# A change to a kernel

A Trainium2 kernel in raw Bass. Each change is traced through the code before it is run; then its result is given, and at the end why.

## The inputs

From the reference program:

~~~python
D_MODEL = 1024
BATCH = 1
SEQ = 128
DEPTH = 2
DEC_BATCH = 1
DEC_SEQ = 512
PAST_LEN = 128
GRID_W = 64
HEAD_DIM = 64
DA_HEADS = 4
DA_WIDTH = DA_HEADS * 2 * HEAD_DIM
NA_HEADS = 8
NA_WIDTH = NA_HEADS * HEAD_DIM
NA_ROWS_MAX = 8
NA_COLS = 16
NA_QUERY_COLS = 16
IN_COLS = 3 * DA_WIDTH + 3 * NA_WIDTH + 2 * D_MODEL
ROPE_BASE = 10000.0
ROPE_PAIRS = HEAD_DIM // 4
QUERY_BLOCK = 128
N_EXPERTS = 16
N_GROUPS = 4
EXPERTS_PER_GROUP = N_EXPERTS // N_GROUPS
TOP_K = 2
D_EXPERT = 256
N_MOD = 6
EPS = 1e-6
kernel_name = "hybrid_diffattn_natten_moe_dit_step"
~~~

The reference program's inputs, by name, type and shape:

~~~text
x_prompt: float32 [1, 128, 1024]
x_sample: float32 [1, 512, 1024]
cache_da_k: float32 [1, 2, 2, 4, 128, 64]
cache_da_v: float32 [1, 2, 4, 128, 128]
cache_na_k: float32 [1, 2, 8, 128, 64]
cache_na_v: float32 [1, 2, 8, 128, 64]
c: float32 [1, 1024]
c_ctx: float32 [1024]
w_mod: float32 [2, 1024, 6144]
b_mod: float32 [2, 6144]
g_norm1: float32 [2, 1024]
g_norm2: float32 [2, 1024]
w_in: float32 [2, 1024, 5120]
g_q_da: float32 [2, 64]
g_k_da: float32 [2, 64]
g_q_na: float32 [2, 64]
g_k_na: float32 [2, 64]
lam_q1: float32 [2, 64]
lam_k1: float32 [2, 64]
lam_q2: float32 [2, 64]
lam_k2: float32 [2, 64]
g_subln: float32 [2, 128]
rpb: float32 [2, 8, 15, 31]
w_br_a: float32 [2, 512, 1024]
w_br_b: float32 [2, 512, 1024]
w_out: float32 [2, 1024, 1024]
w_router: float32 [1024, 16]
b_router: float32 [16]
w_gate: float32 [2, 16, 1024, 256]
w_up: float32 [2, 16, 1024, 256]
w_down: float32 [2, 16, 256, 1024]
~~~

## The kernel

This version passes the check below. Parts that the changes do not touch are left out, as marked.

~~~python
from contextlib import ExitStack
from itertools import count
import numpy as np
import concourse.bass as bass
from concourse import mybir
ALU = mybir.AluOpType
ACT = mybir.ActivationFunctionType
F32, F32R, BF16, F16, I32 = (mybir.dt.float32, mybir.dt.float32r, mybir.dt.bfloat16, mybir.dt.float16,
                              mybir.dt.int32)
AX = mybir.AxisListType
P = 128
D = 1024
DEPTH = 2
NT = 5
KC = D // P
# ... lines 16 to 44 left out
MOE_TILES = N_FULL + N_PAIR
# ... lines 46 to 97 left out
def program(nc, w_stream, w_gu, w_dn, x_in, c_cols, params, b_mod2, vecs, g_norm2, da_kc, da_vc, na_kc, na_vc, na_bias,
# ... lines 99 to 101 left out
    with ctx:
        ring_base = (nc.sbuf_base + 63) // 64 * 64
        top = [ring_base]
        def at(name, shape, dt, kb=None):
            size = int(np.prod(shape[1:])) * (2 if dt == BF16 else 4)
            if kb is None:
                off = top[0]
                top[0] += (size + 31) // 32 * 32
            else:
                off = area + int(kb * 1024)
                assert int(kb * 1024) + size <= AREA_KB * 1024, name
            return nc.alloc_sbuf_tensor_at(name, shape, dt, offset=off)
# ... lines 114 to 124 left out
        xg1 = nc.alloc_sbuf_tensor_at("xg1", [P, D], F32, offset=oh_off)
        dn_b1 = nc.alloc_sbuf_tensor_at("dn_b1", [P, D], F32, offset=oh_off + 4096)
# ... lines 127 to 130 left out
        def in_lo(name, shape, dt, kb):
            return nc.alloc_sbuf_tensor_at(name, shape, dt, offset=hT_lo_off + int(kb * 1024))
        xT = in_lo("xT", [P, KC, P], F32, 0)
        silu_g = in_lo("silu_g", [P, D_EXP], F32, 16)
        hid = in_lo("hid", [P, D_EXP], F32, 17)
        hidT = in_lo("hidT", [P, 2, P], F32, 18)
        ident = at("ident", [P, P], F32)
# ... lines 138 to 149 left out
        ysb1 = nc.alloc_sbuf_tensor_at("ysb1", [P, D], F32, offset=junk_off)
# ... lines 151 to 206 left out
        lam_p = at("lam_p", [P, 2 * HD], F32, 93)
        tri_f = at("tri_f", [P, P], F32, 48)
        x = at("x", [P, NT, D], F32, 0)
        gt = at("gt", [P, 2, D], F32, 20)
        Y1 = [at(f"y1_{t}", [P, D], F32, kb) for t, kb in enumerate((36, 74, 78, 82, 86))]
        Y2 = [at(f"y2_{t}", [P, D], F32, 50 + 4 * t) for t in range(NT)]
        G = at("G", [P, 2, D], F32, 40)
        sh = at("sh", [P, 2, D], F32, 48)
        gn = at("gn", [P, D], F32, 56)
        hrow = at("hrow", [P, NT, D], F32, 60)
        h2T = [at(f"h2T{i}", [P, KC, P], F32, kb) for i, kb in enumerate((56, 84))]
        qT = at("qT", [P, 4, NT * P], F32, 0)
        kT = at("kT", [P, 4, NKEYS], F32, 10)
        v = at("v", [P, 6, 512], F32, 22)
        v_sh = at("v_sh", [P, 3, 512], F32, 34)
        o_a = at("o_a", [P, NT, 512], F32, 40)
        stg = at("stg", [P, 2, NT, 512], F32, 50)
        sq = at("sq", [P, 2, 512], F32, 70)
        rt1 = at("rt1", [P, 512], F32, 74)
        rt2 = at("rt2", [P, 512], F32, 76)
        e_da = at("e_da", [P, 2, 2, 640], F32, 74)
        a_da = at("a_da", [P, 2, 640], F32, 84)
        pT = at("pT", [P, 2, 5, P], F32, 89)
        oTb_hi = at("oTb_hi", [P, 4, NT * P], F32R, 50)
        oTb_lo = at("oTb_lo", [P, 4, NT * P], F32R, 60)
        bias_na = at("bias_na", [P, 2, 2, WKEYS], F32, 74)
        s_na = at("s_na", [P, 2, WKEYS], F32, 80)
        e_na = at("e_na", [P, 2, WKEYS], F32, 83)
        p_na = at("p_na", [P, 2, WKEYS], F32, 86)
        pT_na = at("pT_na", [P, 2, 3, P], F32, 89)
        oTa_hi = at("oTa_hi", [P, 4, NT * P], F32R, 0)
        oTa_lo = at("oTa_lo", [P, 4, NT * P], F32R, 10)
        sg = [at(f"sg{i}", [P, NT, 512], F32, kb) for i, kb in enumerate((20, 30, 40))]
        mixed = at("mixed", [P, NT, D], F32, 70)
        tmp = at("tmp", [P, 2, 512], F32, 90)
        def in_hi(name, shape, dt, kb):
            return nc.alloc_sbuf_tensor_at(name, shape, dt, offset=hT_off + int(kb * 1024))
        raw_p = ([in_hi(f"raw_p{n}", [P, 2, 512], F32, 4 * n) for n in range(5)]
                 + [in_lo(f"raw_p{5 + n}", [P, 2, 512], F32, 4 * n) for n in range(5)]
                 + [at(f"raw_p{10 + n}", [P, 2, 512], F32, kb) for n, kb in enumerate((20, 24, 28, 32, 40, 44))])
        raw_h = [raw_m] + [[at(f"raw_h{2 * b + i}", [P, 2, 512], F32, kb) for i, kb in enumerate(kbs)]
                           for b, kbs in ((1, (28, 32)), (2, (36, 80)))]
        raw_h += raw_h[0:3] + [[in_lo(f"raw_h{2 * b + i}", [P, 2, 512], F32, kb) for i, kb in enumerate(kbs)]
                               for b, kbs in ((6, (0, 4)), (7, (12, 16)))]
        pair_d = in_hi("pair_d", [P, NT * N_GRP, 4, 4], F32, 16)
        one_p = in_hi("one_p", [P, 2 * NT, P], F16, 17.25)
        def in_junk(name, shape, dt, kb):
            return nc.alloc_sbuf_tensor_at(name, shape, dt, offset=junk_off + int(kb * 1024))
        one_t = in_junk("one_t", [P, 2 * NT, MOE_TILES], F16, 0)
        tok_t = in_junk("tok_t", [P, 2 * NT, MOE_TILES], F16, 0.5)
        cand12 = in_junk("cand12", [P, 2, NT, N_EXP], F32, 1)
        w_part = in_junk("w_part", [P, 3, 2 * NT], F16, 1.625)
        row_t = in_junk("row_t", [P, 2 * NT, MOE_TILES], F16, 1)
        w_rest = in_junk("w_rest", [P, 2 * NT], F32, 1.75)
        w_tab = [in_hi("w_tab0", [P, 2 * NT, MOE_TILES], F16, 16), in_hi("w_tab1", [P, 2 * NT, MOE_TILES], F16, 16.5),
                 in_junk("w_tab2", [P, 2 * NT, MOE_TILES], F16, 0.5)]
        for s in range(MU):
            raw.append(nc.alloc_sbuf_tensor_at(f"raw{SLOTS + s}", [P, 2, 512], F32, offset=hi_off[s]))
        pair_gu = [[at("gu_a0", [P, KC * 512], F32, 60), at("gu_b0", [P, KC * 512], F32, 76)],
                   [at("gu_a1", [P, KC * 512], F32, 28), at("gu_b1", [P, KC * 512], F32, 44)]]
# ... lines 267 to 273 stand in the diff
        h2_d = nc.dram_tensor("h2_d", [NT * P, D], F32, kind="Internal").ap()
        sg_d = nc.dram_tensor("sg_d", [len(GATES), NT, P, 512], F32, kind="Internal").ap()
        ye_d = nc.dram_tensor("ye_d", [2 * NT * P, D], F32, kind="Internal").ap()
        ps = ctx.enter_context(nc.psum_tensor("ps", [P, 8, 512], F32))
        ps_flat = ps[:].rearrange("p b n -> p (b n)")
        class Signal:
            def __init__(self, name, n, m=0, unit=1, start=0):
                self.sem, self.name, self.n, self.m, self.unit, self.start = sem(name), name, n, m, unit, start
                self.layer = (n + m * MOE_TILES) * unit
            def at(self, l, k, i=None):
                val = l * self.layer + ((k + 1) * self.unit + self.start)
                return val if i is None else val + self.n * self.unit + i * (self.m * self.unit)
        W_USES = [SLOT_USES[s] if s < SLOTS else 0 for s in range(MSLOTS)]
        loaded = [Signal(f"w_loaded{s}", W_USES[s] + FULL_USES, 0, 16) for s in range(MSLOTS)]
        is_hi = Signal("w_hi", len(SPLITS))
        is_lo = Signal("w_lo", len(SPLITS))
        used = [Signal(f"w_used{s}", W_USES[s] + FULL_USES, 0, 1, 1) for s in range(MSLOTS)]
        gu_loaded = [Signal(f"pair_gu_loaded{b}", N_PAIR, 0, 16) for b in range(2)]
        dn_loaded = [Signal(f"pair_dn_loaded{b}", 2 * N_PAIR, 0, 16) for b in range(2)]
        gu_used = Signal("pair_gu_used", N_PAIR)
        dn_used = Signal("pair_dn_used", N_PAIR)
        s_const = sem("const_loaded")
        s_x = sem("x_loaded")
        s_zero = sem("zeros_ready")
        s_cact = sem("silu_c")
        s_cond = sem("cond_loaded")
        p_loaded = [sem(f"p_loaded{i}") for i in range(KC // 2)]
        p_used = sem("p_used")
        s_tri = sem("tri_cast")
        s_modini = sem("mod_bias")
        dve_chain = Signal("dve_chain", 0)
        act_chain = Signal("act_chain", ACT_CHAIN)
        m_loaded = [Signal(f"m_loaded{i}", 2 * KC, 0, 16) for i in range(2)]
        m_used = [Signal(f"m_used{i}", 2 * KC, 0, 1, 1) for i in range(2)]
        h_uses = [len(range(b, KC, 3)) for b in range(3)]
        h_loaded = [Signal(f"h_loaded{b}", h_uses[b], 0, 32) for b in range(3)]
        h_used = [Signal(f"h_used{b}", h_uses[b]) for b in range(3)]
        vec_loaded = Signal("vec_loaded", 1, 0, 16)
        mt_done = Signal("mt_done", 1)
        mt_ready = Signal("mt_ready", 1)
        nr_ready = Signal("nr_ready", NT)
        xn_ready = Signal("xn_ready", NT)
        hx_done = Signal("hx_done", 2 * NT)
        hf_act = Signal("hf_act", NT)
        hf_dve = Signal("hf_dve", NT)
        h_hi = Signal("h_hi", 2 * NT)
        h_lo = Signal("h_lo", 2 * NT)
        root_in = Signal("root_in", 2 * NT)
        root_out = Signal("root_out", 2 * NT)
        ws_done = Signal("ws_done", 1)
        ws_parts = Signal("ws_parts", 1)
        ws_ready = Signal("ws_ready", 1)
        gate_done = Signal("gate_done", len(GATES) * (NT - 1))
        sg_ready = Signal("sg_ready", N_GATES)
        sg_stored = [Signal(f"sg_stored{b}", N_GATES // 2, 0, 16) for b in range(2)]
        sg_loaded = [Signal(f"sg_loaded{i}", 1, 0, 16) for i in range(len(BRANCHES))]
        modrow_ready = Signal("modrow_ready", MOD_GROUPS)
        mod_stored = Signal("mod_stored", 2 * (MOD_GROUPS - 1), 0, 16)
        par_loaded = Signal("par_loaded", 1, 0, 16)
        nmod_loaded = Signal("norm_mod_loaded", 3, 0, 16)
        shift_loaded = Signal("shift_loaded", 2, 0, 16)
        gate_loaded = Signal("gate_loaded", 4, 0, 16)
        lam_sum = Signal("lam_sum", 1)
        lam_exp = Signal("lam_exp", 1)
        xsq_done = Signal("xsq_done", 3 * NT)
        rs_in = Signal("rs_in", 5)
        rs_out = Signal("rs_out", 5)
        h_ready = Signal("h_ready", NT)
        x_spilled = Signal("x_spilled", 1, 0, 16)
        x_back = Signal("x_back", 1, 0, 16)
        tr_done = Signal("tr_done", len(TR))
        tr_act = Signal("tr_act", len(TR))
        tr_dve = Signal("tr_dve", len(TR_SPLIT_NO))
        pj_done = Signal("pj_done", (NT - 1) * len(PJ))
        pj_act = Signal("pj_act", NT * len(PJ_ACT))
        pj_dve = Signal("pj_dve", NT * len(PJ_DVE))
        sum_ready = Signal("sum_ready", 4 * NT)
        qk_ready = Signal("qk_ready", 4 * NT)
        ctx_k = Signal("ctx_k", 2, 0, 16)
        ctx_v = Signal("ctx_v", 2, 0, 16)
        kv_out = Signal("kv_out", 4, 0, 16)
        v_shifted = Signal("v_shifted", 2, 0, 16)
        sc_done = Signal("sc_done", 2 * len(DA_UNITS))
        mx_done = Signal("mx_done", 2 * len(DA_UNITS))
        ex_done = Signal("ex_done", 2 * len(DA_UNITS))
        cb_done = Signal("cb_done", len(DA_UNITS))
        av_done = Signal("av_done", NT)
        oc_done = Signal("oc_done", NT)
        oss_done = Signal("oss_done", NT)
        oa_ready = Signal("oa_ready", NT)
        bias_ld = [Signal(f"bias_ld{b}", 8, 0, 16) for b in range(2)]
        nsc_done = Signal("nsc_done", len(NA_UNITS))
        nmx_done = Signal("nmx_done", len(NA_UNITS))
        nex_done = Signal("nex_done", len(NA_UNITS))
        np_done = Signal("np_done", len(NA_UNITS))
        nav_done = Signal("nav_done", NT)
        nob_hi = Signal("nob_hi", NT)
        nob_done = Signal("nob_done", NT)
        mixed_ready = Signal("mixed_ready", NT)
        xu_half = Signal("xu_half", NT)
        xu_done = Signal("xu_done", NT)
        h2_stored = Signal("h2_stored", NT, 0, 16)
        rt_done = Signal("rt_done", NT)
        tanh_done = Signal("tanh_done", 1)
        member_ready = Signal("member_ready", 1)
        pos_done = Signal("pos_done", 1)
        one_ready = Signal("one_ready", 2)
        inv_done = Signal("inv_done", 1)
        inv_ready = Signal("inv_ready", 1)
# ... lines 383 to 389 stand in the diff
        hid_done = Signal("hid_done", MOE_TILES)
        ht_done = Signal("ht_done", MOE_TILES)
        ht_act = Signal("ht_act", MOE_TILES)
        y_act = Signal("y_act", MOE_TILES)
        y_dve = Signal("y_dve", MOE_TILES)
        y_stored = [Signal(f"y_stored{b}", half[b], 0, 16) for b in range(2)]
        gathered = [Signal(f"gathered{t}", 2, 0, 16) for t in range(NT)]
        x_ready = Signal("x_ready", NT)
        def mslot(e, s):
            return MU * (e % 2) + s
        def mload(e, s):
            return W_USES[mslot(e, s)] + e // 2
        def unit_used(l, e, s):
            w = mslot(e, s)
            return used[w].sem, used[w].at(l, mload(e, s))
        def gate_up_done(l, n):
            kind, i = SCHED[n]
            return unit_used(l, i, 3) if kind == "full" else (gu_used.sem, gu_used.at(l, PAIR_AT.index(n)))
        def down_done(l, n):
            kind, i = SCHED[n]
            return unit_used(l, i, 5) if kind == "full" else (dn_used.sem, dn_used.at(l, PAIR_AT.index(n)))
        s_out = sem("out_stored")
        def sums(l, kind, t):
            if t < NT - 1:
                return pj_done.sem, pj_done.at(l, PJ.index(kind) * (NT - 1) + t)
            u = FIRST[kind] + KQ[kind[0]] - 1
            return used[u % SLOTS].sem, used[u % SLOTS].at(l, u // SLOTS)
        def gate_sum(l, g):
            b, t = g // NT, g % NT
            if t < NT - 1:
                return gate_done.sem, gate_done.at(l, b * (NT - 1) + t)
            u = FIRST[GATES[b]] + 3
            return used[u % SLOTS].sem, used[u % SLOTS].at(l, u // SLOTS)
        def sg_stage(g):
            if g < N_GATES // 2:
                return stg[:, g // NT, g % NT, :]
            return sq[:, g % 2, :]
        def col_scale(c, cond):
            return mT[:, c % 4, 2 + c // 4, cond:cond + 1]
        def col_shift(c, cond):
            return mT[:, c % 4, c // 4, cond:cond + 1]
        rows_f = lambda t: Y1[t][:].rearrange("p (a b) -> p a b", b=P)
        gu_rows = w_gu.rearrange("(l e p) n -> l e p n", e=N_EXP, p=P)
        dn_rows = w_dn.rearrange("(l k e p) n -> l k e p n", k=2, e=N_EXP, p=P)
        blk = ctx.enter_context(nc.Block())
        uslot = [u % SLOTS for u in range(NU)]
        GI = lambda c: 0 if c == 0 else 1
        def gain(name, heads=8):
            a, b = PAR[name]
            return par[:, a:b].unsqueeze(1).to_broadcast([P, heads, b - a])
        @blk.sync
        def _(sp):
            for s in range(MSLOTS):
                sp.sem_inc(used[s].sem, 1)
            for i in range(2):
                sp.sem_inc(m_used[i].sem, 1)
            for kc in range(KC):
                for i in range(2):
                    sp.dma_start(raw_p[2 * kc + i][:], w_stream[0, NU + 2 * kc + i]).then_inc(p_loaded[kc // 2], 16)
            for i in range(KC // 2):
                sp.wait_ge(p_loaded[i], 64)
            for l in range(DEPTH):
                def mod_pair(g, p):
                    n = (g - 1) * KC + p
                    if l >= 1 and n == 0:
                        sp.wait_ge(h_used[0].sem, h_used[0].at(l - 1, h_uses[0] - 1))
# ... lines 456 to 459 left out
                def head_pair(p):
                    if l + 1 == DEPTH:
# ... lines 462 to 470 left out
                    if p >= 3:
                        sp.wait_ge(h_used[b].sem, h_used[b].at(l, p // 3 - 1))
                    for i in range(2):
                        sp.dma_start(raw_h[p][i][:], w_stream[l + 1, NU + 2 * p + i]).then_inc(h_loaded[b].sem, 16)
                def load_back(l):
                    for b in range(2):
                        sp.wait_ge(y_stored[b].sem, y_stored[b].at(l, half[b] - 1))
# ... lines 478 to 507 left out
                def weights(j, units):
                    e = sp.value_load(etab[0:1, j:j + 1], min_val=0, max_val=N_EXP - 1)
                    for k in units:
# ... lines 511 to 514 left out
                        src = gu_rows[l, e, :, k * D:(k + 1) * D] if k < 4 else dn_rows[l, k - 4, e]
# ... lines 516 to 520 left out
                sp.wait_ge(xg_loaded[0].sem, xg_loaded[0].at(l, 0))
# ... lines 522 to 527 left out
            load_back(DEPTH - 1)
            for t in range(NT):
                sp.wait_ge(x_ready.sem, x_ready.at(DEPTH - 1, t))
# ... lines 531 to 533 left out
        def _(po):
# ... lines 535 to 537 left out
            def load_par(l):
                po.dma_start(par[:], params[l].partition_broadcast(P)).then_inc(par_loaded.sem, 16)
            load_vecs(0)
            for dst, src in ((ident[:], consts[0]), (tri_f[:], consts[1]),
# ... lines 542 to 545 left out
            load_par(0)
            po.dma_start(mod_d[:, :, :], b_mod2).then_inc(s_modini, 16)
            po.wait_ge(s_modini, 16)
            for l in range(DEPTH):
# ... lines 550 to 557 left out
                def load_vec(dst, which, cond, s):
                    po.dma_start(dst, mod_d[l, cond, which * D:(which + 1) * D].partition_broadcast(P)).then_inc(s.sem, 16)
# ... lines 560 to 573 left out
                po.wait_ge(qk_ready.sem, qk_ready.at(l, NT))
                po.dma_start(dk_out[0, l].rearrange("h m s d -> s (h m) d"),
                             stg[:, 1, 0, :].rearrange("p (a d) -> p a d", d=HD)).then_inc(kv_out.sem, 16)
                store_mod(1)
                po.wait_ge(pj_act.sem, pj_act.at(l, NT * 2))
                po.dma_start(dv_out[0, l].rearrange("h s d -> s h d"),
                             v[:, 5, :].rearrange("p (h d) -> p h d", h=DA_HEADS)).then_inc(kv_out.sem, 16)
                for g in range(N_GATES // 2):
                    store_gate(g)
                po.wait_ge(kv_out.sem, kv_out.at(l, 1))
                po.wait_ge(sc_done.sem, sc_done.at(l, 2 * len(DA_UNITS) - 1))
                po.dma_start(kT[:, :, CTX:CTX + P], na_kc[l]).then_inc(ctx_k.sem, 16)
                po.wait_ge(av_done.sem, av_done.at(l, NT - 1))
                po.dma_start(v[:, 4, :], na_vc[l]).then_inc(ctx_v.sem, 16)
                po.wait_ge(qk_ready.sem, qk_ready.at(l, 3 * NT))
                po.dma_start(nk_out[0, l].rearrange("h s d -> s h d"),
                             stg[:, 1, 0, :].rearrange("p (a d) -> p a d", d=HD)).then_inc(kv_out.sem, 16)
                store_mod(2)
                po.wait_ge(pj_act.sem, pj_act.at(l, NT * 6 - 1))
                po.dma_start(nv_out[0, l].rearrange("h s d -> s h d"),
                             v[:, 5, :].rearrange("p (h d) -> p h d", h=NA_HEADS)).then_inc(kv_out.sem, 16)
                po.dma_start(v_sh[0:64, :, :], v[64:128, 0:3, :]).then_inc(v_shifted.sem, 16)
                po.dma_start(v_sh[64:128, :, :], v[0:64, 1:4, :]).then_inc(v_shifted.sem, 16)
                for j in range(16):
                    if j == 0:
                        po.wait_ge(kv_out.sem, kv_out.at(l, 3))
                    if j < 2:
                        po.wait_ge(qk_ready.sem, qk_ready.at(l, 4 * NT - 1))
                    else:
                        po.wait_ge(nmx_done.sem, nmx_done.at(l, NA_HEADS + 2 * (j - 2) + 1))
                    po.dma_start(bias_na[:, j % 2, :, :], na_bias[l, j]).then_inc(bias_ld[j % 2].sem, 16)
                    if j % 2 == 0:
                        store_gate(N_GATES // 2 + j // 2)
                for g in range(N_GATES - 2, N_GATES):
                    store_gate(g)
                def load_gates(i):
                    po.dma_start(sg[i % 3][:], sg_d[GATE_OF_BRANCH[i]].rearrange("t p n -> p t n")).then_inc(sg_loaded[i].sem, 16)
                po.wait_ge(nav_done.sem, nav_done.at(l, NT - 1))
                for b in range(2):
                    po.wait_ge(sg_stored[b].sem, sg_stored[b].at(l, 7 - b))
                load_gates(0)
                load_gates(1)
                po.wait_ge(tr_done.sem, tr_done.at(l, TR_NO[("o", NT - 1)]))
                for b in range(2):
                    po.wait_ge(sg_stored[b].sem, sg_stored[b].at(l, N_GATES // 2 - 1))
                load_gates(2)
                po.wait_ge(pj_dve.sem, pj_dve.at(l, NT - 1))
                load_gates(3)
                po.wait_ge(mixed_ready.sem, mixed_ready.at(l, NT - 1))
                po.dma_start(x[:], x_spill if l >= 1 else x_in).then_inc(x_back.sem, 16)
                po.wait_ge(mod_stored.sem, mod_stored.at(l, 3))
                for cond in range(2):
                    load_vec(gt[:, cond, :], 2, cond, gate_loaded)
                norm_vecs()
                for t in range(NT):
                    if t == NT - 1:
                        po.wait_ge(xu_done.sem, xu_done.at(l, NT - 1))
                        if l + 1 < DEPTH:
                            load_vecs(l + 1)
# ... lines 633 to 644 stand in the diff
                    for h in range(2):
                        c = 2 * PAIRS[q] + h
                        po.indirect_dma_start(pair_gu[q % 2][h][:], None, w_gu,
                                              bass.IndirectOffsetOnAxis(eidx[:, 0, c:c + 1], 0),
                                              bounds_check=(l + 1) * N_EXP * P - 1, oob_is_err=False
                                              ).then_inc(gu_loaded[q % 2].sem, 16)
                def pair_down(q):
                    if q >= 2:
                        po.wait_ge(dn_used.sem, dn_used.at(l, q - 2))
                    for k in range(2):
                        for h in range(2):
                            c = 2 * PAIRS[q] + h
                            po.indirect_dma_start(pair_dn[q % 2][h][k][:], None, w_dn,
                                                  bass.IndirectOffsetOnAxis(eidx[:, 1 + k, c:c + 1], 0),
                                                  bounds_check=(2 * l + k + 1) * N_EXP * P - 1, oob_is_err=False
                                                  ).then_inc(dn_loaded[q % 2].sem, 16)
                def store_rows(n):
                    po.wait_ge(y_act.sem, y_act.at(l, n))
                    po.wait_ge(y_dve.sem, y_dve.at(l, n))
                    po.indirect_dma_start(ye_d, bass.IndirectOffsetOnAxis(row_i[:, XD_COL[n]:XD_COL[n] + 1], 0),
                                          ysb[n % 2][:], None, bounds_check=2 * NT * P - 1,
                                          oob_is_err=False).then_inc(y_stored[n % 2].sem, 16)
                po.wait_ge(h2_stored.sem, h2_stored.at(l, NT - 1))
                po.wait_ge(inv_ready.sem, inv_ready.at(l, 0))
                rows(0)
                if l + 1 < DEPTH:
# ... lines 671 to 687 stand in the diff
                        store_rows(n - 2)
                    if n - 2 in PAIR_AT[:-2]:
                        pair_down(PAIR_AT.index(n - 2) + 2)
                    if n - 2 == PAIR_AT[-2]:
                        po.wait_ge(dn_used.sem, dn_used.at(l, N_PAIR - 2))
                        for cond in range(2):
                            load_vec(gt[:, cond, :], 5, cond, gate_loaded)
                store_rows(MOE_TILES - 2)
                store_rows(MOE_TILES - 1)
            for s in (kv_out, mod_stored, h2_stored, y_stored[0], y_stored[1], sg_stored[0], sg_stored[1]):
                po.wait_ge(s.sem, s.layer * DEPTH)
            po.wait_ge(x_spilled.sem, x_spilled.layer * (DEPTH - 1))
        @blk.scalar
        def _(act):
            act.dma_start(x[:], x_in).then_inc(s_x, 16)
            act.wait_ge(s_zero, 2)
            act.wait_ge(s_cond, 16)
            act.activation(c_act[:, :, 0:2], c_raw[:], ACT.Silu).then_inc(s_cact, 1)
            for l in range(DEPTH):
                def split_hi(s, n):
                    act.wait_ge(loaded[s].sem, loaded[s].at(l, n))
                    act.activation(hi[s][:], raw[s][:], ACT.Copy).then_inc(is_hi.sem, 1)
                def next_hi(w):
                    act.wait_ge(loaded[w].sem, loaded[w].at(l + 1, 0))
                    act.wait_ge(*unit_used(l, N_FULL - 1, w))
                    act.activation(hi[w][:], raw[w][:], ACT.Copy).then_inc(is_hi.sem, 1)
                def unit_hi(w):
                    split_hi(uslot[w], w // SLOTS)
                def ahead(u):
                    w = u + LOOK
                    if w < NU:
                        unit_hi(w)
                def gate(g):
                    act.wait_ge(*gate_sum(l, g))
                    if g == NT:
                        act.wait_ge(kv_out.sem, kv_out.at(l, 1))
                    if g >= N_GATES // 2 + 2:
                        act.wait_ge(sg_stored[g % 2].sem, sg_stored[g % 2].at(l, g // 2 - 1))
                    act.activation(sg_stage(g), ps[:, 7, :], ACT.Tanh, scale=0.5).then_inc(sg_ready.sem, 1)
                def rs_stage(k):
                    act.wait_ge(rs_in.sem, rs_in.at(l, k))
                    ins = act.activation(rs_0[:], rs_v[:], ACT.Ln)
                    ins.then_inc(act_chain.sem, 1)
                    act.wait_ge(act_chain.sem, act_chain.at(l, k))
                    act.activation(rs_0[:], rs_0[:], ACT.Exp, scale=-0.5).then_inc(rs_out.sem, 1)
                def evac(key, dst, scale=1.0):
                    n = TR_NO[key]
                    act.wait_ge(tr_done.sem, tr_done.at(l, n))
                    cols = dst.shape[1] * dst.shape[2]
                    src = ps[:, 5 + n % 2, 0:cols].rearrange("p (a b) -> p a b", b=P)
                    act.activation(dst, src, ACT.Copy, scale=scale).then_inc(tr_act.sem, 1)
                def square_half(c, t):
                    if c == 0:
                        act.wait_ge(xu_half.sem, xu_half.at(l, t))
                    else:
                        act.wait_ge(xu_done.sem, xu_done.at(l, t))
                    act.wait_ge(xsq_done.sem, xsq_done.at(l, (1 + c) * NT + t - 1))
                    act.activation(junk[:], x[:, t, c * 512:(c + 1) * 512], ACT.Square,
                                   accum_out=ssum[:, 8 * c + t:8 * c + t + 1]).then_inc(xsq_done.sem, 1)
                def mid_root(t):
                    act.wait_ge(root_in.sem, root_in.at(l, NT + t))
                    act.activation(n0[:, t:t + 1], nv[:, t:t + 1], ACT.Sqrt, scale=1.0 / D).then_inc(root_out.sem, 1)
# ... lines 750 to 944 left out
                def x_in_act(n):
                    for j in range(2):
                        act.wait_ge(xt_done.sem, xt_done.at(l, 2 * n + j))
                        act.activation(xT[:, 4 * j:4 * j + 4, :],
                                       ps[:, 5 + j, :].rearrange("p (a b) -> p a b", b=P), ACT.Copy).then_inc(xt_act.sem, 1)
                def ys(n):
# ... lines 951 to 953 left out
                    if n == 0:
                        act.wait_ge(ws_ready.sem, ws_ready.at(l, 0))
# ... lines 956 to 958 left out
                for n in range(MOE_TILES):
# ... lines 960 to 968 left out
                    if after is None and l + 1 < DEPTH:
# ... lines 970 to 972 left out
                if l + 1 < DEPTH:
# ... lines 974 to 977 left out
        def _(dve):
# ... lines 979 to 987 left out
            for l in range(DEPTH):
# ... lines 989 to 1043 left out
                def head_rows(l):
                    if l >= 1:
                        dve.wait_ge(mod_stored.sem, mod_stored.at(l - 1, 3))
                        dve.wait_ge(h_used[(KC - 1) % 3].sem, h_used[(KC - 1) % 3].at(l - 1, (KC - 1) // 3))
# ... lines 1048 to 1059 left out
                def mean_square(t):
                    dve.wait_ge(xsq_done.sem, xsq_done.at(l, t))
                    dve.tensor_scalar(nv[:, t:t + 1], xss[:, t:t + 1], 1.0 / D, EPS, ALU.mult, ALU.add).then_inc(root_in.sem, 1)
                def inverse_root(k, t):
# ... lines 1064 to 1068 left out
                    after(chained(dve.tensor_scalar(nr[:, c], nr[:, c], -0.5 if k == 0 else -0.5 / D, 1.5,
# ... lines 1070 to 1334 left out
                after(chained(dve.tensor_scalar(ssum[:, 0:NT], ssum[:, 0:NT], D * EPS, None, ALU.add)))
# ... lines 1336 to 1425 left out
                def ys(n):
# ... lines 1427 to 1429 left out
                    if n == 0:
                        dve.wait_ge(ws_ready.sem, ws_ready.at(l, 0))
# ... lines 1432 to 1449 left out
                if l + 1 < DEPTH:
                    head_rows(l + 1)
                for n in range(MOE_TILES):
# ... lines 1453 to 1455 left out
                    if n == 0:
                        dve.wait_ge(ws_done.sem, ws_done.at(l, 0))
                        TS(row_i[:], ps[:, 4, 2 * MOE_TILES:3 * MOE_TILES], float(2 * NT * P), None, ALU.add)
                        TS(w_slot[:], ps[:, 4, MOE_TILES:2 * MOE_TILES], 1.0 / W_UNIT, None, ALU.mult).then_inc(ws_ready.sem, 1)
                    if n >= 1:
                        ys(n - 1)
                    if n == 1 and l + 1 < DEPTH:
                        head_vectors(l + 1)
                    if nxt is None and l + 1 < DEPTH:
# ... lines 1465 to 1467 left out
                if l + 1 < DEPTH:
# ... lines 1469 to 1474 left out
        def _(pe):
            def keep_busy(n, bank):
                for _ in range(n):
                    pe.matmul(ps[:, bank, 0:4 * HD], ident[:], rope_c[:].rearrange("p a b -> p (a b)"), start=True, stop=True)
            def head_rows_in(l, t):
# ... lines 1480 to 1483 left out
                for j in range(2):
                    for q in range(4):
                        c = 4 * j + q
                        ins = pe.transpose(ps[:, 5 + j, q * P:(q + 1) * P], Y1[t][:, c * P:(c + 1) * P], ident[:])
# ... lines 1488 to 1501 left out
            def head_columns(l):
                pe.wait_ge(modrow_ready.sem, modrow_ready.at(l, 0))
                for j in range(4):
                    ins = pe.transpose(ps[:, 1, j * P:(j + 1) * P], modrow[:, j * P:(j + 1) * P], ident[:])
# ... lines 1506 to 1510 left out
            for l in range(DEPTH):
# ... lines 1512 to 1525 left out
                def head_pair(p):
                    if l + 1 == DEPTH:
# ... lines 1528 to 1537 left out
                    ins.then_inc(h_used[b].sem, 1)
                def fill_pair(p, n):
                    head_pair(p)
                    if l + 1 == DEPTH:
                        keep_busy(n, 1)
                def transposes(key, srcs):
# ... lines 1544 to 1550 left out
                    for j, src in enumerate(srcs):
                        ins = pe.transpose(ps[:, 5 + n % 2, j * P:(j + 1) * P], src, ident[:])
# ... lines 1553 to 1766 left out
                        transposes(("m", t, j), blocks(mixed[:, t, 512 * j:512 * j + 512]))
                def m_behind(t):
                    if t >= 1:
                        m_transposes(t - 1)
                def m_split(k, t):
                    if k > 0:
                        return
                    pe.wait_ge(tr_dve.sem, tr_dve.at(l, TR_SPLIT_NO[("m", t, 1)]))
                project(BRANCHES[0], oTb_hi, oTb_lo, before_tile=o_transposes)
                pe.wait_ge(tr_dve.sem, tr_dve.at(l, TR_SPLIT_NO[("o", NT - 1)]))
                project(BRANCHES[1], oTa_hi, oTa_lo)
                project(BRANCHES[2], oTb_hi, oTb_lo)
                project_by_tile(BRANCHES[3], oTa_hi, oTa_lo, m_behind)
                m_transposes(NT - 1)
                def router(t):
                    if t == 0:
                        pe.wait_ge(pj_dve.sem, pj_dve.at(l, PJ_DVE.index(("w_out", 1)) * NT))
                    pe.wait_ge(tr_act.sem, tr_act.at(l, TR_NO[("h2", t, 1)]))
                    for k in range(KC):
                        ins = pe.matmul(ps[:, 0, t * N_EXP:(t + 1) * N_EXP], h2T[t % 2][:, k, :], wr[:, k, :],
                                        start=(k == 0), stop=(k == KC - 1))
                    ins.then_inc(rt_done.sem, 1)
                def h2_transposes(t):
                    pe.wait_ge(h_ready.sem, h_ready.at(l, t))
                    for j in range(2):
                        transposes(("h2", t, j), blocks(hrow[:, t, 512 * j:512 * j + 512]))
                def w_out_behind(t):
                    if t >= 2:
                        router(t - 2)
                    if t >= 1:
                        h2_transposes(t - 1)
                project(("w_out", 0), hT_hi, hT_lo, before_tile=m_split,
                        after_unit=lambda k: head_pair(k // 2) if k % 2 else None)
                project_by_tile(("w_out", 1), hT_hi, hT_lo, w_out_behind)
                fill_pair(2, 2)
                keep_busy(1, 1)
                router(NT - 2)
                keep_busy(1, 1)
                h2_transposes(NT - 1)
                keep_busy(1, 1)
                router(NT - 1)
                fill_pair(3, 2)
                keep_busy(5, 1)
                pe.wait_ge(member_ready.sem, member_ready.at(l, 0))
                for t in range(NT + 1):
                    out = ps[:, 3, t * N_EXP:(t + 1) * N_EXP]
                    for j in range(t):
                        ins = pe.matmul(out, ones_b[:], member[:, j, :], start=(j == 0), stop=(j == NT - 1))
                    if t < NT:
                        pe.matmul(out, tri[:], member[:, t, :], start=(t == 0), stop=True)
                ins.then_inc(pos_done.sem, 1)
                fill_pair(4, 2)
                keep_busy(9, 1)
                for j in range(2):
                    pe.wait_ge(one_ready.sem, one_ready.at(l, j))
                    for i in range(j * NT, (j + 1) * NT):
                        ins = pe.matmul(ps[:, 4, 0:MOE_TILES], one_p[:, i, :], tok_t[:, i, :],
                                        start=(i == 0), stop=(i == 2 * NT - 1))
                ins.then_inc(inv_done.sem, 1)
                for p in range(5, KC):
# ... lines 1827 to 1837 stand in the diff
                    pe.wait_ge(xt_act.sem, xt_act.at(l, 2 * n + 1))
                    if n >= 1:
                        pe.wait_ge(hid_done.sem, hid_done.at(l, n - 1))
                    if kind == "pair":
                        q = PAIR_AT.index(n)
                        pe.wait_ge(gu_loaded[q % 2].sem, gu_loaded[q % 2].at(l, q // 2 * 2 + 1))
                        for kc in range(KC):
                            for h in range(2):
                                cs = slice(HALF * h, HALF * h + HALF)
                                ins = pe.matmul(ps[cs, 0, :], xT[:, kc, cs], pair_gu[q % 2][h][:, kc * 512:(kc + 1) * 512],
                                                start=(kc == 0), stop=(kc == KC - 1))
                        ins.then_inc(gu_used.sem, 1)
                        return
                    for k in range(4):
                        w = mslot(i, k)
                        pe.wait_ge(loaded[w].sem, loaded[w].at(l, mload(i, k)))
                        for j in range(2):
                            kc = 2 * k + j
                            ins = pe.matmul(ps[:, 0, :], xT[:, kc, :], raw[w][:, j, :], start=(kc == 0), stop=(kc == KC - 1))
                        ins.then_inc(used[w].sem, 1)
                def down(n):
                    kind, i = SCHED[n]
                    pe.wait_ge(ht_act.sem, ht_act.at(l, n))
                    if n >= 1:
                        pe.wait_ge(y_act.sem, y_act.at(l, n - 1))
                        pe.wait_ge(y_dve.sem, y_dve.at(l, n - 1))
                    q = PAIR_AT.index(n) if kind == "pair" else None
                    for k in range(2):
                        if kind == "full":
                            w = mslot(i, 4 + k)
                            pe.wait_ge(loaded[w].sem, loaded[w].at(l, mload(i, 4 + k)))
                            for c in range(2):
                                ins = pe.matmul(ps[:, 2 + c, :], hidT[:, k, :], raw[w][:, c, :], start=(k == 0), stop=(k == 1))
                            ins.then_inc(used[w].sem, 1)
                            continue
                        if k == 0:
                            pe.wait_ge(dn_loaded[q % 2].sem, dn_loaded[q % 2].at(l, q // 2 * 4 + 3))
                        for c in range(2):
                            for h in range(2):
                                cs = slice(HALF * h, HALF * h + HALF)
                                ins = pe.matmul(ps[cs, 2 + c, :], hidT[:, k, cs], pair_dn[q % 2][h][k][:, c * 512:(c + 1) * 512],
                                                start=(k == 0), stop=(k == 1))
                        if k == 1:
                            ins.then_inc(dn_used.sem, 1)
                def hid_transposes(n):
                    pe.wait_ge(hid_done.sem, hid_done.at(l, n))
                    for j in range(2):
                        ins = pe.transpose(ps[:, 7, j * P:(j + 1) * P], hid[:, j * P:(j + 1) * P], ident[:])
                    ins.then_inc(ht_done.sem, 1)
                def slot_weights():
                    pe.wait_ge(ws_parts.sem, ws_parts.at(l, 0))
                    for k in range(3):
                        for i in range(2 * NT):
                            ins = pe.matmul(ps[:, 4, MOE_TILES:2 * MOE_TILES], one_p[:, i, :], w_tab[k][:, i, :],
                                            start=(k == 0 and i == 0), stop=(k == 2 and i == 2 * NT - 1))
                    for i in range(2 * NT):
                        ins = pe.matmul(ps[:, 4, 2 * MOE_TILES:3 * MOE_TILES], one_p[:, i, :], row_t[:, i, :],
                                        start=(i == 0), stop=(i == 2 * NT - 1))
                    ins.then_inc(ws_done.sem, 1)
                x_transposes(0)
                keep_busy(2, 1)
                for n in range(MOE_TILES):
# ... lines 1900 to 1906 left out
                    if n == 0 and l + 1 < DEPTH:
# ... lines 1908 to 1924 left out
def layouts(a):
    L = DEPTH
# ... lines 1927 to 1929 left out
    for c in range(0, 1024, 512):
        by_map = a["w_in"][:, :, c:c + 512].reshape(L, D, 2, DA_HEADS, HD)
        w_in[:, :, c:c + 512] = by_map.swapaxes(2, 3).reshape(L, D, 512)
# ... lines 1933 to 1943 left out
    w_dn = a["w_down"].reshape(L, N_EXP, 2, P, D).transpose(0, 2, 1, 3, 4).reshape(L * 2 * N_EXP * P, D)
    latents = a["x_sample"][0].reshape(ROWS, GRID_W, D).transpose(1, 0, 2).reshape(4, P, D)
# ... lines 1946 to 1985 left out
def kernel(**inputs):
# ... lines 1987 to 1993 left out
    outs = {"y_out": (P, NT, D), "dk_out": (1, DEPTH, DA_HEADS, 2, P, HD), "dv_out": (1, DEPTH, DA_HEADS, P, 2 * HD),
            "nk_out": (1, DEPTH, NA_HEADS, P, HD), "nv_out": (1, DEPTH, NA_HEADS, P, HD)}
# ... lines 1996 to 1999 left out
    latents = y[1:].reshape(GRID_W, ROWS, D).transpose(1, 0, 2).reshape(1, ROWS * GRID_W, D)
    new_dk = np.ascontiguousarray(np.swapaxes(got["dk_out"], 2, 3))
    return (y[0:1], latents, new_dk, got["dv_out"], got["nk_out"], got["nv_out"])
~~~

## The check

Each version is built for the chip and then run in the instruction-level simulator with its race detector on. The run must end, and the outputs must be finite and agree with the reference within bounds. A version can fail by a data race, a semaphore race, a deadlock, NaN or inf, wrong values, a read of memory that it has not written, or a refusal by the build. The simulator fills memory that was never written with NaN and refuses most reads of bytes that still belong to an earlier tile.

## Change 1, to the kernel above

~~~diff
--- before.py
+++ after.py
@@ -267,7 +267,7 @@
         pair_dn = [[[at("dn_a00", [P, D], F32, 20), at("dn_a01", [P, D], F32, 24)],
                     [in_hi("dn_b00", [P, D], F32, 16), dn_b1]],
                    [[in_hi(f"dn_{c}1{k}", [P, D], F32, 8 * h + 4 * k) for k in range(2)] for h, c in enumerate("ab")]]
-        xg = [in_lo("xg0", [P, D], F32, 8), xg1]
+        xg = [in_lo("xg0", [P, D], F32, 8), xg1, in_lo("xg2", [P, D], F32, 4)]
         ysb = [in_lo("ysb0", [P, D], F32, 12), ysb1]
         x_spill = nc.dram_tensor("x_spill", [P, NT, D], F32, kind="Internal").ap()
         mod_d = nc.dram_tensor("mod_d", [DEPTH, 2, 6 * D], F32, kind="Internal").ap()
@@ -383,7 +383,7 @@
         etab_ready = Signal("etab_ready", 1)
         eidx_ready = Signal("eidx_ready", 1)
         half = [(MOE_TILES + 1 - b) // 2 for b in range(2)]
-        xg_loaded = [Signal(f"xg_loaded{b}", half[b], 0, 16) for b in range(2)]
+        xg_loaded = [Signal(f"xg_loaded{b}", len(range(b, MOE_TILES, 3)), 0, 16) for b in range(3)]
         xt_done = Signal("xt_done", 2 * MOE_TILES)
         xt_act = Signal("xt_act", 2 * MOE_TILES)
         silu_done = Signal("silu_done", MOE_TILES)
@@ -633,12 +633,12 @@
                     po.wait_ge(h_ready.sem, h_ready.at(l, t))
                     po.dma_start(h2_d[t * P:(t + 1) * P, :], hrow[:, t, :]).then_inc(h2_stored.sem, 16)
                 def rows(n):
-                    if n >= 2:
-                        po.wait_ge(xt_done.sem, xt_done.at(l, 2 * (n - 2) + 1))
-                    po.indirect_dma_start(xg[n % 2][:], None, h2_d,
+                    if n >= 3:
+                        po.wait_ge(xt_done.sem, xt_done.at(l, 2 * (n - 3) + 1))
+                    po.indirect_dma_start(xg[n % 3][:], None, h2_d,
                                           bass.IndirectOffsetOnAxis(inv_i[:, XD_COL[n]:XD_COL[n] + 1], 0),
                                           bounds_check=NT * P - 1, oob_is_err=False
-                                          ).then_inc(xg_loaded[n % 2].sem, 16)
+                                          ).then_inc(xg_loaded[n % 3].sem, 16)
                 def pair_gate_up(q):
                     if q >= 2:
                         po.wait_ge(gu_used.sem, gu_used.at(l, q - 2))
@@ -671,17 +671,19 @@
                     for b in range(3):
                         po.wait_ge(h_used[b].sem, h_used[b].at(l, 1))
                 rows(1)
+                rows(2)
                 po.wait_ge(eidx_ready.sem, eidx_ready.at(l, 0))
                 pair_gate_up(0)
-                po.wait_ge(ws_ready.sem, ws_ready.at(l, 0))
-                pair_down(0)
-                pair_gate_up(1)
-                pair_down(1)
-                if l + 1 < DEPTH:
-                    load_par(l + 1)
                 for n in range(MOE_TILES):
-                    if n + 2 < MOE_TILES:
-                        rows(n + 2)
+                    if n + 3 < MOE_TILES:
+                        rows(n + 3)
+                    if n == 1:
+                        po.wait_ge(ws_ready.sem, ws_ready.at(l, 0))
+                        pair_down(0)
+                        pair_gate_up(1)
+                        pair_down(1)
+                        if l + 1 < DEPTH:
+                            load_par(l + 1)
                     if n - 1 in PAIR_AT[:-2]:
                         pair_gate_up(PAIR_AT.index(n - 1) + 2)
                     if n >= 2:
@@ -1827,11 +1829,11 @@
                     fill_pair(p, 4)
                     keep_busy(1, 1)
                 def x_transposes(n):
-                    pe.wait_ge(xg_loaded[n % 2].sem, xg_loaded[n % 2].at(l, n // 2))
+                    pe.wait_ge(xg_loaded[n % 3].sem, xg_loaded[n % 3].at(l, n // 3))
                     for j in range(2):
                         for q in range(4):
                             c = 4 * j + q
-                            ins = pe.transpose(ps[:, 5 + j, q * P:(q + 1) * P], xg[n % 2][:, c * P:(c + 1) * P], ident[:])
+                            ins = pe.transpose(ps[:, 5 + j, q * P:(q + 1) * P], xg[n % 3][:, c * P:(c + 1) * P], ident[:])
                         ins.then_inc(xt_done.sem, 1)
                 def gate_up(n):
                     kind, i = SCHED[n]
~~~

### Trace

1. The diff, in order.
 - Line 270: `xg` gains a third buffer `xg2`, made by `in_lo` at 4 KiB, [P, 1024] F32.
 - Line 386: `xg_loaded` grows from two semaphores to three, with n = `len(range(b, MOE_TILES, 3))`.
 - `rows(n)`: the reuse wait moves from n-2 to n-3; the buffer and semaphore are picked by n % 3.
 - The expert phase of the Pool queue: `rows(2)` is added after `rows(1)`. The `ws_ready` wait, `pair_down(0)`, `pair_gate_up(1)`, `pair_down(1)` and `load_par(l + 1)` move into the loop at n == 1. The loop gathers n + 3 ahead.
 - `x_transposes(n)`: n % 3 picks semaphore and buffer, and n // 3 is the use index.

2. Semaphore arithmetic of `xg_loaded`. `at(l, k)` is `l * layer + (k + 1) * 16`, with layer = 16 × the number of tiles n congruent to b mod 3. Tile 0 waits sem 0 for 16, tile 3 waits it for 32, and tile 1 waits sem 1 for 16. In layer 1 tile 0 waits for layer + 16, and layer 0 gave exactly one 16 per use. A second load on one semaphore is issued only after `xt_done` of tile n-3, and the PE waited for the earlier load before that, so two loads never share a count. The sync wait `xg_loaded[0].at(l, 0)` still names tile 0. The counts agree.

3. Buffer reuse. Tile 3 reuses `xg[0]` after `xt_done.at(l, 1)`, the second increment of tile 0. Tile 4 waits `xt_done.at(l, 3)`, tile 1. The last trip gathers MOE_TILES-1 behind tile MOE_TILES-4. `xt_done` rides on the last transpose of each half, so the reads of that tile are over. Rotation between the three buffers holds.

4. Can the moved block starve the PE? At n = 0 Pool issues `rows(3)`, waiting for the transposes of tile 0. At n = 1 it issues `rows(4)`, waiting for those of tile 1, then waits `ws_ready`. That signal comes from the vector engine at its n == 0, after `ws_done`. The first use of the moved loads is `dn_loaded` in `down` of the first pair tile. `PAIR_AT` and the PE loop (lines 1900 to 1906) are left out, so whether tile 1's transposes precede that `down` cannot be decided here. Nothing printed forms a cycle.

5. Moved waits. `pair_down(0)`, `pair_gate_up(1)` and `pair_down(1)` stay behind `ws_ready` and keep their mutual order. At n = 1 the block precedes the `n - 1 in PAIR_AT[:-2]` line, so a later pair cannot overtake pairs 0 and 1. Moving them later opens no earlier access.

6. Which bytes does `xg2` take? In the `in_lo` region: `xT` is 8 × 128 × 4 = 4096 bytes at 0, so 0 to 4 KiB; `xg2` is 4 to 8; `xg0` is 8 to 12; `ysb0` is 12 to 16; `silu_g` 16 to 17; `hid` 17 to 18; `hidT` 18 to 19. Among the buffers of the expert phase the gap at 4 to 8 is free, with no space growth.

7. Other tenants of that gap: `raw_h`. The list is `[raw_m]` (0), pairs 1 and 2, then `raw_h[0:3]` again as 3, 4, 5, then `in_lo` entries `(6, (0, 4)), (7, (12, 16))`. So `raw_h[6][1]` is [P, 2, 512] F32, 4096 bytes at 4 KiB: exactly the bytes of `xg2`. `raw_h[6][0]` lies under `xT`, and `raw_h[7]` under `ysb0` and 16 to 20. The old `xg0` at 8 to 12 was the one 4 KiB hole these pairs leave. `raw_p6` also lies at 4 to 8, but it belongs to the opening of the kernel.

8. Is pair 6 over before the first write of `xg2`? The sync engine loads it by `sp.dma_start(raw_h[p][i][:], w_stream[l + 1, NU + 2 * p + i])` after, for p = 6, `h_used[b].at(l, 1)` with p // 3 - 1 = 1. Sets are counted by `range(b, KC, 3)`: set 0 holds pairs 0, 3, 6; set 1 holds 1, 4, 7; set 2 holds 2, 5. Hence index 1 means pairs 3, 4 and 5.

9. On Pool, before the gathers, layer 0 waits `h2_stored`, `inv_ready`, issues `rows(0)`, and waits `h_used[b].at(l, 1)` for b = 0, 1, 2. That proves pairs 3, 4 and 5 consumed. Then `rows(1)` into `xg1`, and at once `rows(2)`: the test `if n >= 3` is false, so it has no wait of its own. Pair 6 is `h_used[0].at(l, 2)`, which nothing on this path waits for.

10. Does another wait cover it indirectly? `inv_ready` follows `inv_done`, which the PE raises before `for p in range(5, KC)`. The PE then runs `fill_pair` for 5, 6, 7 in program order, and only afterwards `x_transposes(0)`. A Pool wait on `xt_done` would therefore have proved pair 6 finished, but `rows(2)` has none; the first is in `rows(3)`. After pair 5's increment the PE goes on to pair 6 and Pool goes on to `rows(2)` with no edge between them.

11. What does the collision hold? The sync DMA into `raw_h[6][1]`, and its use in PE pair 6 (its matmul lines are left out, but the load and the `h_used` count are printed), against the indirect DMA into 4 to 8 KiB. The unseen sync lines 462 to 470 may delay the load, yet cannot put pair 6's use before `rows(2)`. The Trainium skill's DMA page says DMAs are ordered only by the completion semaphore; different queues order nothing. Layer 1 has no head pairs, so the fault lies in layer 0.

12. Other new accesses. The indirect gather into `xg2` has the same shape and index form as into `xg0`, and `inv_i` is written before `inv_ready`. The PE reads `xg[2]` after its own load. `xT` at 0 to 4 is written after `xt_done`, hence after pair 6 on the PE. These places are sound.

13. Weighing: the finding is an unordered overlap in layer 0 between the gather of tile 2 and head pair 6 in the same 4 KiB. Should the timing lose, weights or rows would be corrupted, giving wrong values, but the race detector needs only the missing order and meets it first. The possible stall of step 4 is undecided and later. The forecast is a data race.

Verdict before the run: it fails with a data race (chance of passing: 4 in 100).

### Result

The version failed with a data race.

~~~text
RaceCondition: Single-core race (core 0)
WRITE(xg2_242) without proper synchronization with prior op READ(raw_h13_210) which is PE instruction #2652, but this WRITE is only synchronized with PE instructions through #2648. The current op is SDMA packets on SWDGE queue 0 (qPoolDynamic) engines 0,1,2,3,4,5,6,7,8,9,10,11,12,13,14,15 (#82 on engine 0).
Prior Instruction I-11538 :  PE Matmult out=[dt.float32@ps_set+265728:[[4096, 32], [1, 512]]] in=[dt.float32@raw_h13_210_set:[[1024, 128], [1, 512]], dt.float32@c_act_91_set+192:[[256, 128], [1, 32]]] start_tensor_calc=False stop_tensor_calc=False tile_size=(128, 32) tile_position=(0, 64) 
Current Instruction I-2125 :  PL DMACopy out=[dt.float32@xg2_242_set:[[1024, 128], [1, 1024]]] in=[dt.float32@h2_d_set:[[1024, 640], [1, 1024]], dt.int32@inv_i_125_set+10:[[18, 128], [1, 1]], R[Pool_val_639_2123]] queue=qPoolDynamic mode=Copy oob_is_err=False cce_op=AluOpType.bypass single_packet=False ant_dge_precooked=False  update:S[xg_loaded2]+=16
~~~

## Trying a fix

Steps 7 to 10 found this: `xg2_242` is `rows(2)`'s destination, `raw_h13_210` is `raw_h[6][1]`, and PE #2652 lies beyond the proven #2648. The added `rows(2)` needs pair 6's `h_used` count; waiting there leaves `rows(0)` and `rows(1)` early and keeps three buffers.

~~~diff
--- before.py
+++ after.py
@@ -672,4 +672,6 @@
                         po.wait_ge(h_used[b].sem, h_used[b].at(l, 1))
                 rows(1)
+                if l + 1 < DEPTH:
+                    po.wait_ge(h_used[0].sem, h_used[0].at(l, 2))
                 rows(2)
                 po.wait_ge(eidx_ready.sem, eidx_ready.at(l, 0))
~~~

Set 0 holds pairs 0, 3 and 6, so `h_used[0].at(0, 2)` is 3, reached when pair 6's matmuls end; the PE waited for its load before them. Pair 6 precedes `x_transposes(0)` and likely needs nothing that Pool issues later, so no cycle is expected. Layer 1 skips the wait, having no head pairs. No bytes are added. The moved `pair_down` block behind left-out PE lines remains the main risk. Chance of passing: 88 in 100.

The patched version passed the check.

The run confirms that the wait on pair 6 closes the race and that Pool's added wait does not deadlock in the simulator; the patched version was not run on a chip. The patch cures the fault. In layer 0 `pair_gate_up(0)`, which follows on Pool's queue, now also waits for pair 6. The forecast's "the PE waited for its load before them" is a guess at left-out lines.

## Why change 1 failed

The rule, from the code and the message, is that a DMA write must be ordered behind an earlier read of the same bytes by another engine, here by a wait on Pool, direct or through a chain. Before the change `rows(2)` wrote `xg[0]` at 8 KiB, behind `xt_done` of tile 0.

A chip could be harmed too (not run): the Trainium skill's architecture page calls unsynchronised concurrent access to the same memory a real hazard, and pair 6 could multiply gathered rows.

The trace in hindsight. Steps 7 to 10 decided it, and they hold.

Step 4 left open whether the moved block could stall PE; the patched version keeps that block and ran to its end, so in the simulator it does not hang the PE. Step 12's claim that `inv_i` is written before `inv_ready` rests on left-out lines, as does the pairing of p with set p % 3 in step 8, which the message's offender and the repair agree with. The wrong values of step 13 were not seen: the run stopped at the race.

To carry over. When a buffer rotation gains a slot placed in overlaid memory, list every tenant of those bytes and check that the slot's first write, which skips the reuse wait, is still ordered behind the last access to each earlier tenant, read or write, and that each later tenant is ordered behind the slot's last use.
